# A change to a kernel

A Trainium2 kernel in Tile for eight cores. Each change is traced through the code before it is run; then its result is given, and at the end why.

## The inputs

From the reference program:

~~~python
D_MODEL = 1024
BATCH = 1
SEQ = 2048
DEPTH = 1
N_META = 16
D_MIX = D_MODEL
D_CONV = D_MIX // 2
CONV_WIDTH = 31
GLA_HEADS = 4
GLA_DV = (D_MIX - D_CONV) // GLA_HEADS
GLA_DK = GLA_DV // 2
GLA_GATE_RANK = 16
GLA_TAU = 16.0
CHUNK = 64
D_FF = 4 * D_MODEL
LN_EPS = 1e-5
DEEPNORM_ALPHA = (2.0 * DEPTH) ** 0.25
DEEPNORM_BETA = (8.0 * DEPTH) ** -0.25
SPLIT_SIZES = (D_CONV, D_CONV,
               GLA_HEADS * GLA_DK, GLA_HEADS * GLA_DK,
               GLA_HEADS * GLA_DV, GLA_HEADS * GLA_DV,
               GLA_GATE_RANK)
D_IN = sum(SPLIT_SIZES)
SPLIT_IDX = tuple(int(i) for i in np.cumsum(SPLIT_SIZES)[:-1])
kernel_name = "hymba_conformer_gla_deepnorm"
_first_inputs = setup_float32
_narrow_inputs = setup_float32
~~~

The reference program's inputs, by name, type and shape, before any split over the cores:

~~~text
x: bfloat16 [1, 2048, 1024]
meta_tokens: bfloat16 [16, 1024]
ln_in_g: bfloat16 [1024]
ln_in_b: bfloat16 [1024]
w_in: bfloat16 [1, 1024, 2576]
conv_w: bfloat16 [1, 31, 512]
conv_b: bfloat16 [1, 512]
conv_ln_g: bfloat16 [1, 512]
conv_ln_b: bfloat16 [1, 512]
gate_up: bfloat16 [1, 16, 256]
gate_bias: bfloat16 [1, 256]
gla_norm_g: bfloat16 [1, 128]
w_out: bfloat16 [1, 1024, 1024]
ln1_g: bfloat16 [1, 1024]
ln1_b: bfloat16 [1, 1024]
w_ff1: bfloat16 [1, 1024, 4096]
w_ff2: bfloat16 [1, 4096, 1024]
ln2_g: bfloat16 [1, 1024]
ln2_b: bfloat16 [1, 1024]
~~~

## The kernel

This version passes the check below.

~~~python
import numpy as np
import ml_dtypes
from concourse import mybir, bass
from concourse.libnrt import PhysicalAddress, get_dma_mask_from_physical, logical_to_physical_core_id
F32 = mybir.dt.float32
BF = mybir.dt.bfloat16
U16 = mybir.dt.uint16
AF = mybir.ActivationFunctionType
OP = mybir.AluOpType
ET = mybir.EngineType
ALPHA = 2.0 ** 0.25
EPS = 1e-5
GROUPS = [list(range(8))]
KT = 8
TOK = 256
HALO = 32
NT = TOK + HALO
def input_shard_spec():
    return {}
def _tables():
    ident = np.eye(128, dtype=np.float32)
    s = np.arange(128)[:, None]
    c = np.arange(128)[None, :]
    mask = ((s // 64 == c // 64) & (s <= c)).astype(np.float32)
    stack = (np.arange(128)[:, None] % 32 == np.arange(32)[None, :]).astype(np.float32)
    consts = np.concatenate([ident, mask, stack], axis=1).astype(ml_dtypes.bfloat16)
    percore = np.zeros((8, 30), np.float32)
    for r in range(8):
        percore[r, 0] = 1.0 if r == 0 else 0.0
        percore[r, 1] = 0.0 if r == 0 else 1.0
        for p in range(2):
            for j in range(7):
                percore[r, 2 + 7 * p + j] = 1.0 if j < r else 0.0
                percore[r, 16 + 7 * p + j] = 0.0 if j < r else 1.0
    return consts, percore
def kernel(tc, ins, outs):
    nc = tc.nc
    out = outs[0][0]
    consts_np, percore_np = _tables()
    consts_d = nc.inline_tensor(consts_np, name="consts_tab")
    percore_d = nc.inline_tensor(percore_np, name="percore_tab")
    pid = nc.partition_id()
    x = ins["x"][0]
    w_in = ins["w_in"][0].rearrange("(k p) c -> p k c", p=128)
    w_out = ins["w_out"][0].rearrange("(k p) c -> p k c", p=128)
    w1 = ins["w_ff1"][0].rearrange("(k p) c -> p k c", p=128)
    w2 = ins["w_ff2"][0].rearrange("(f p) c -> p f c", p=128)
    from contextlib import ExitStack
    with ExitStack() as es:
        P = es.enter_context(tc.tile_pool(name="p", bufs=1))
        W = es.enter_context(tc.tile_pool(name="w", bufs=1))
        T = es.enter_context(tc.tile_pool(name="t", bufs=2))
        E_cm = tc.tile_pool(name="e", bufs=1)
        E = E_cm.__enter__()
        PS = es.enter_context(tc.tile_pool(name="ps", bufs=8, space=bass.MemoryType.PSUM))
        es.enter_context(tc.manual_schedule())
        def ps(shape, dt=F32):
            return PS.tile(shape, dt, tag="ps", name="ps")
        V, A, G, M = nc.vector, nc.scalar, nc.gpsimd, nc.tensor
        xt = [E.tile([128, 1024], BF, name=f"x{t}", tag=("vt", "yb")[t]) for t in range(2)]
        xh = E.tile([48, 1024], BF, name="xh", tag="xh_osq")
        consts = P.tile([128, 288], BF, name="consts")
        pc = P.tile([128, 30], F32, name="pc")
        vrow = E.tile([18, 128], BF, name="vrow")
        cw = E.tile([32, 512], BF, name="cw")
        gup = E.tile([16, 256], BF, name="gup")
        vrowb = E.tile([32, 128], BF, name="vrowb")
        warm = P.tile([128, 512], BF, name="warm")
        V.memset(warm[:], 1.0)
        row = lambda ap: ap.rearrange("(r f) -> r f", f=128)
        nc.sync.dma_start(xt[0][:], x[bass.ds(pid * TOK, 128), :])
        nc.scalar.dma_start(xt[1][:], x[bass.ds(pid * TOK + 128, 128), :])
        hoff = (pid * TOK + 2048 - 32) % 2048
        nc.sync.dma_start(xh[0:32, :], x[bass.ds(hoff, 32), :])
        nc.scalar.dma_start(consts[:], consts_d[:, :])
        nc.sync.dma_start(xh[32:48, :], ins["meta_tokens"][:, :])
        nc.scalar.dma_start(vrow[0:8, :], row(ins["ln_in_g"]))
        nc.sync.dma_start(vrow[8:16, :], row(ins["ln_in_b"]))
        nc.scalar.dma_start(vrow[16:18, :], row(ins["gate_bias"][0]))
        nc.sync.dma_start(gup[:], ins["gate_up"][0])
        nc.scalar.dma_start(pc[:], percore_d[bass.ds(pid, 1), :].partition_broadcast(128))
        V.memset(cw[:], 0.0)
        voff = {"ln_in_g": 0, "ln_in_b": 8, "gate_bias": 16, "conv_b": 18, "conv_ln_g": 22, "conv_ln_b": 26, "gla_norm_g": 30, "ln1_g": 31, "ln1_b": 39}
        nvec = 29
        wg = W.tile([128, 8, 16], BF, name="wg")
        wk = W.tile([128, 8, 256], BF, name="wk")
        wv = W.tile([128, 8, 512], BF, name="wv", tag="w8", bufs=6)
        wcv = W.tile([128, 8, 512], BF, name="wcv", tag="w8", bufs=6)
        wcg = W.tile([128, 8, 512], BF, name="wcg", tag="w8", bufs=6)
        wq = W.tile([128, 8, 256], BF, name="wq")
        wr = W.tile([128, 8, 512], BF, name="wr", tag="w8", bufs=6)
        nc.sync.dma_start(wk[:], w_in[:, :, 1280:1536])
        nc.sync.dma_start(wg[:], w_in[:, :, 2560:2576])
        nc.sync.dma_start(wv[:], w_in[:, :, 1536:2048])
        nc.sync.dma_start(cw[0:31, :], ins["conv_w"][0])
        nc.sync.dma_start(wcg[:], w_in[:, :, 512:1024])
        nc.sync.dma_start(vrowb[0:4, :], row(ins["conv_b"][0]))
        nc.sync.dma_start(wcv[:], w_in[:, :, 0:512])
        nc.sync.dma_start(vrowb[4:8, :], row(ins["conv_ln_g"][0]))
        nc.sync.dma_start(vrowb[8:12, :], row(ins["conv_ln_b"][0]))
        nc.sync.dma_start(vrowb[12:13, :], row(ins["gla_norm_g"][0]))
        nc.sync.dma_start(vrowb[13:21, :], row(ins["ln1_g"][0]))
        nc.sync.dma_start(vrowb[21:29, :], row(ins["ln1_b"][0]))
        nc.sync.dma_start(wq[:], w_in[:, :, 1024:1280])
        nc.sync.dma_start(wr[:], w_in[:, :, 2048:2560])
        wo = [W.tile([128, 4, 1024], BF, name=f"wo{i}", tag="w8", bufs=6) for i in range(2)]
        for i in range(2):
            nc.sync.dma_start(wo[i][:], w_out[:, 4 * i:4 * i + 4, :])
        ident = consts[:, 0:128]
        stack = consts[:, 256:288]
        amask = consts[:, 128:256].bitcast(U16)
        nhalf = P.tile([128, 1], F32, name="nhalf")
        G.memset(nhalf[:], -0.5)
        epst = P.tile([128, 1], F32, name="epst")
        G.memset(epst[:], EPS)
        onese = E.tile([128, 32], BF, name="onese")
        G.memset(onese[:], 1.0 / 128)
        onesc = E.tile([128, 128], BF, name="onesc")
        G.memset(onesc[:], 1.0 / 512)
        ones1 = E.tile([128, 128], BF, name="ones1")
        G.memset(ones1[:], 1.0)
        rst = E.tile([128, NT], F32, name="rst")
        G.memset(rst[:], 1.0)
        for c in (0, 16, 32, 96, 160, 224):
            G.memset(rst[:, c:c + 1], 0.0)
        kdm4 = E.tile([128, 2, 4, 32], BF, name="kdm4")
        G.memset(kdm4[:], 0.0)
        AT = [E.tile([128, 4, 128], BF, name=f"AT{h}") for h in range(2)]
        for h in range(2):
            G.memset(AT[h][:], 0.0)
        gsc = E.tile([128, 2, 7], F32, name="gsc")
        G.memset(gsc[:], 0.0)
        gini = E.tile([128, 2, 7], F32, name="gini")
        G.memset(gini[:], 0.0)
        G.memset(gini[:, :, 0:1], 1.0)
        A.activation(epst[:], nhalf[:], AF.Softplus)
        def rstd(ve, n, w=1):
            rs = T.tile([128, w], F32, name=f"rs{w}", bufs=4)
            G.tensor_tensor(out=rs[:n], in0=ve, in1=nhalf[:n].to_broadcast([n, w]), op=OP.pow)
            return rs
        def ln_stats(srcs, n):
            st = T.tile([128, 2, 6], F32, name="st", bufs=4)
            for i, s_ in enumerate(srcs):
                V.bn_stats(st[:n, i, :], s_)
            mv = T.tile([128, 2], F32, name="mv", bufs=4)
            V.bn_aggr(mv[:n], st[:n])
            ve = T.tile([128, 1], F32, name="ve", bufs=4)
            V.tensor_scalar(out=ve[:n], in0=mv[:n, 1:2], scalar1=EPS, scalar2=None, op0=OP.add)
            return mv, rstd(ve[:n], n)
        pwarm = ps([128, 512])
        for _ in range(13):
            M.matmul(pwarm[:], lhsT=warm[:, 0:128], rhs=warm[:], start=True, stop=True)
        sT = E.tile([128, 8, NT], BF, name="sT")
        xn = [E.tile([128, 1024], BF, name=f"xn{t}", tag=f"xn{t}") for t in range(2)]
        xnh = E.tile([48, 1024], BF, name="xnh", tag="xnh_co")
        vec = P.tile([128, 48], F32, name="vec")
        ngb = P.tile([128, 2], F32, name="ngb")
        def vcol(n, i):
            return vec[:, voff[n] + i:voff[n] + i + 1]
        hsum = T.tile([48, 1], F32, name="hsum")
        hmu = T.tile([48, 1], F32, name="hmu")
        hsq = T.tile([48, 1], F32, name="hsq")
        A.activation(xnh[:], xh[:], AF.Copy, accum_out=hsum[:])
        A.activation(hmu[:], hsum[:], AF.Copy, scale=-1.0 / 1024)
        A.activation(xnh[:], xh[:], AF.Square, bias=hmu[:], accum_out=hsq[:])
        mv0, rs0 = ln_stats([xt[0][:, 0:512], xt[0][:, 512:1024]], 128)
        mv1, rs1 = ln_stats([xt[1][:, 0:512], xt[1][:, 512:1024]], 128)
        V.tensor_scalar(out=xn[0][:], in0=xt[0][:], scalar1=mv0[:, 0:1], scalar2=rs0[:], op0=OP.subtract, op1=OP.mult)
        pv = ps([128, 18], BF)
        M.transpose(pv[:], vrow[:], ident[:18, :18])
        V.tensor_copy(vec[:, 0:18], pv[:])
        V.tensor_scalar(out=ngb[:], in0=vec[:, 16:18], scalar1=-1.0, scalar2=None, op0=OP.mult)
        V.tensor_scalar(out=xn[1][:], in0=xt[1][:], scalar1=mv1[:, 0:1], scalar2=rs1[:], op0=OP.subtract, op1=OP.mult)
        hve = T.tile([48, 1], F32, name="hve")
        V.tensor_scalar(out=hve[:], in0=hsq[:], scalar1=1.0 / 1024, scalar2=EPS, op0=OP.mult, op1=OP.add)
        rsh = rstd(hve[:], 48)
        def tr_evac(xsrc, t, g, b, dstf):
            pts = []
            for q4 in range(2):
                pt = ps([128, 4, 128], BF)
                pts.append(pt)
                for j in range(4):
                    k = 4 * q4 + j
                    M.transpose(pt[:, j, :], xsrc[:, k * 128:(k + 1) * 128], ident)
            for j in range(4):
                V.tensor_scalar(out=dstf(j), in0=pts[0][:, j, :], scalar1=vcol(g, j), scalar2=vcol(b, j), op0=OP.mult, op1=OP.add)
                A.activation(dstf(4 + j), pts[1][:, j, :], AF.Identity, bias=vcol(b, 4 + j), scale=vcol(g, 4 + j))
        tr_evac(xn[0], 0, "ln_in_g", "ln_in_b", lambda k: sT[:, k, HALO:HALO + 128])
        V.tensor_scalar(out=xnh[:], in0=xh[:], scalar1=hmu[:], scalar2=rsh[:48], op0=OP.add, op1=OP.mult)
        pth = ps([128, 8, 48], BF)
        for k in range(8):
            M.transpose(pth[:, k, :], xnh[:, k * 128:(k + 1) * 128], ident[:48, :48])
        tr_evac(xn[1], 1, "ln_in_g", "ln_in_b", lambda k: sT[:, k, HALO + 128:NT])
        hT = E.tile([128, 8, 32], BF, name="hT")
        tmpm = E.tile([128, 8, 16], BF, name="tmpm")
        V.tensor_copy(hT[:, :, 0:16], pth[:, :, 0:16])
        V.tensor_scalar(out=tmpm[:], in0=pth[:, :, 32:48], scalar1=pc[:, 0:1], scalar2=None, op0=OP.mult)
        V.scalar_tensor_tensor(out=hT[:, :, 16:32], in0=pth[:, :, 16:32], scalar=pc[:, 1:2], in1=tmpm[:], op0=OP.mult, op1=OP.add)
        V.tensor_tensor(out=hT[:], in0=hT[:], in1=vec[:, 0:8].unsqueeze(2).to_broadcast([128, 8, 32]), op=OP.mult)
        V.tensor_tensor(out=sT[:, :, 0:HALO], in0=hT[:], in1=vec[:, 8:16].unsqueeze(2).to_broadcast([128, 8, 32]), op=OP.add)
        sTa = E.tile([128, 8, TOK], BF, name="sTa")
        def proj(w, c0, m, lo, hi):
            p_ = ps([128, hi - lo])
            for k in range(KT):
                M.matmul(p_[:m, :], lhsT=w[:, k, c0:c0 + m], rhs=sT[:, k, lo:hi], start=(k == 0), stop=(k == KT - 1))
            return p_
        pg = proj(wg, 0, 16, 0, NT)
        gd = E.tile([16, NT], BF, name="gd")
        V.tensor_copy(gd[:], pg[:16, :])
        pk = [proj(wk, 0, 128, 0, NT)]
        eb = E.tile([128, 2, NT], F32, name="eb")
        ke = E.tile([128, 2, NT], BF, name="ke")
        bcs = E.tile([128, 2, NT], F32, name="bcs")
        kd = E.tile([128, 2, TOK], BF, name="kd")
        sps = []
        for p in range(2):
            pz = ps([128, NT])
            M.matmul(pz[:], lhsT=gup[:, p * 128:(p + 1) * 128], rhs=gd[:], start=True, stop=True)
            sp = E.tile([128, NT], F32, name="sp", bufs=2)
            A.activation(sp[:], pz[:], AF.Softplus, bias=ngb[:, p:p + 1], scale=-1.0)
            sps.append(sp)
        A.activation(epst[:], nhalf[:], AF.Exp)
        pk.append(proj(wk, 128, 128, 0, NT))
        vt = E.tile([128, 2, 512], BF, name="vt", tag="vt")
        vm = E.tile([128, 512], BF, name="vm")
        def vproj(t):
            p_ = ps([128, 512])
            for k in range(KT):
                M.matmul(p_[:], lhsT=sT[:, k, HALO + t * 128:HALO + (t + 1) * 128], rhs=wv[:, k, :], start=(k == 0), stop=(k == KT - 1))
            return p_
        for p in range(2):
            V.tensor_tensor_scan(bcs[:, p, :], rst[:], sps[p][:], 0.0, OP.mult, OP.add)
        pv0 = vproj(0)
        enb = [E.tile([128, NT], F32, name="enb", bufs=2) for _ in range(2)]
        for p in range(2):
            A.activation(enb[p][:], bcs[:, p, :], AF.Exp, scale=1.0 / 16)
            A.activation(eb[:, p, :], bcs[:, p, :], AF.Exp, scale=-1.0 / 16)
        for p in range(2):
            V.tensor_tensor(out=ke[:, p, :], in0=pk[p][:], in1=enb[p][:], op=OP.mult)
            for n in range(4):
                e = HALO + 64 * (n + 1)
                V.tensor_scalar(out=kd[:, p, 64 * n:64 * (n + 1)], in0=ke[:, p, e - 64:e], scalar1=eb[:, p, e - 1:e], scalar2=None, op0=OP.mult)
            V.tensor_scalar(out=kdm4[:, p, :, 16:32], in0=ke[:, p, 16:32].unsqueeze(1).to_broadcast([128, 4, 16]),
                            scalar1=eb[:, p, 31:32], scalar2=pc[:, 0:1], op0=OP.mult, op1=OP.mult)
        A.activation(vt[:, 0, :], pv0[:], AF.Copy)
        pv1 = vproj(1)
        pvm = ps([128, 512])
        for k in range(KT):
            g = k % 4
            M.matmul(pvm[32 * g:32 * g + 32, :], lhsT=sT[:, k, 0:32], rhs=wv[:, k, :], start=(k < 4), stop=(k >= 4), tile_position=(0, 32 * g))
        A.activation(vt[:, 1, :], pv1[:], AF.Copy)
        A.activation(vm[:], pvm[:], AF.Copy)
        pcw = ps([128, 4, 32], BF)
        for ct in range(4):
            M.transpose(pcw[:, ct, :], cw[:, ct * 128:(ct + 1) * 128], ident[:32, :32])
        cwT = E.tile([128, 4, 32], BF, name="cwT")
        A.activation(cwT[:], pcw[:], AF.Copy)
        dg = E.tile([128, 4, 32, 32], BF, name="dg", tag="dg")
        for ct in range(4):
            G.tensor_tensor(out=dg[:, ct], in0=cwT[:, ct].unsqueeze(2).to_broadcast([128, 32, 32]),
                            in1=stack.unsqueeze(1).to_broadcast([128, 32, 32]), op=OP.mult)
        hc = E.tile([128, 4, NT], BF, name="hc")
        def conv_in(ct):
            pgt = proj(wcg, ct * 128, 128, 0, NT)
            th = E.tile([128, NT], BF, name="th", bufs=2)
            A.activation(th[:], pgt[:], AF.Tanh, scale=0.5)
            pvl = proj(wcv, ct * 128, 128, 0, NT)
            tv = E.tile([128, NT], BF, name="tv", bufs=2)
            A.activation(tv[:], pvl[:], AF.Copy, scale=0.5)
            return th, tv
        def conv_gate(ct, thv):
            th, tv = thv
            V.scalar_tensor_tensor(out=hc[:, ct, :], in0=th[:], scalar=1.0, in1=tv[:], op0=OP.add, op1=OP.mult)
            V.tensor_scalar(out=hc[:, ct, 0:16], in0=hc[:, ct, 0:16], scalar1=pc[:, 1:2], scalar2=None, op0=OP.mult)
        kdt = E.tile([128, 2, 2, 128], BF, name="kdt")
        kdmt = E.tile([128, 2, 128], BF, name="kdmt")
        Pn = E.tile([128, 5, 2], F32, name="Pn")
        V.memset(Pn[:, 0, :], 1.0)
        ptk = ps([128, 2, 3, 128], BF)
        for p in range(2):
            for t in range(2):
                M.transpose(ptk[:, p, t, :], kd[:, p, t * 128:(t + 1) * 128], ident)
            M.transpose(ptk[:, p, 2, :], kdm4[:, p].rearrange("q a b -> q (a b)"), ident)
        V.tensor_copy(kdmt[:], ptk[:, :, 2, :])
        for p in range(2):
            V.tensor_copy(kdt[:, p], ptk[:, p, 0:2, :])
        thv0 = conv_in(0)
        dsm = ps([128, 2, 128])
        for p in range(2):
            for hh in range(2):
                h = 2 * p + hh
                M.matmul(dsm[64 * hh:64 * hh + 64, p, :], lhsT=kdmt[:, p, 64 * hh:64 * hh + 64], rhs=vm[:, h * 128:(h + 1) * 128], start=True, stop=True)
        dsp = [ps([128, 2, 2, 128]) for _ in range(2)]
        for t in range(2):
            for p in range(2):
                for hf in range(2):
                    for hh in range(2):
                        h = 2 * p + hh
                        M.matmul(dsp[hf][64 * hh:64 * hh + 64, t, p, :], lhsT=kdt[64 * hf:64 * hf + 64, p, t, 64 * hh:64 * hh + 64],
                                 rhs=vt[64 * hf:64 * hf + 64, t, h * 128:(h + 1) * 128], start=True, stop=True)
        for n in range(4):
            e = HALO + 64 * (n + 1)
            G.tensor_tensor(out=Pn[:, n + 1, :], in0=Pn[:, n, :], in1=eb[:, :, e - 1], op=OP.mult)
        Sl = E.tile([128, 4, 2, 128], F32, name="Sl")
        pay = E.tile([128, 260], U16, name="pay")
        allp = E.tile([128, 8, 260], U16, name="allp")
        V.tensor_copy(Sl[:, 0], dsm[:])
        for n in range(4):
            e = HALO + 64 * (n + 1)
            for p in range(2):
                dst = Sl[:, n + 1, p, :] if n < 3 else pay[:, p * 128:(p + 1) * 128].bitcast(BF)
                V.scalar_tensor_tensor(out=dst, in0=Sl[:, n, p, :], scalar=eb[:, p, e - 1:e], in1=dsp[n % 2][:, n // 2, p, :], op0=OP.mult, op1=OP.add)
        G.tensor_copy(pay[:, 256:260].bitcast(F32), Pn[:, 4, :])
        with tc.collective(replica_groups=GROUPS, shared_outs=[allp[:]], sems=1) as cc:
            inc = cc.remote_dma_broadcast_einops(allp[:], pay[:], remote_sem=cc.sems[0], repeat="R p f -> S p R f")
            cc.wait_inc(cc.sems[0], inc, acquire=[allp[:]])
        gate_d = P.tile([1, 8], U16, name="gate_d")
        nc.sync.dma_start(gate_d[:], allp[0:1, 0, 0:8])
        w1t = []
        for i in range(3):
            t_ = W.tile([128, 8, 1024], BF, name=f"w1_{i}", tag="w16", bufs=3)
            for q in range(2):
                nc.sync.dma_start(t_[:, 4 * q:4 * q + 4, :], w1[:, 4 * q:4 * q + 4, i * 1024:(i + 1) * 1024])
            w1t.append(t_)
        conv_gate(0, thv0)
        conv_gate(1, conv_in(1))
        conv_gate(2, conv_in(2))
        pvb = ps([128, 32], BF)
        M.transpose(pvb[:, :nvec], vrowb[:nvec, :], ident[:nvec, :nvec])
        V.tensor_copy(vec[:, 18:18 + nvec], pvb[:, :nvec])
        conv_gate(3, conv_in(3))
        qe = E.tile([128, 2, TOK], BF, name="qe")
        for p in range(2):
            pq = proj(wq, p * 128, 128, HALO, NT)
            V.scalar_tensor_tensor(out=qe[:, p, :], in0=pq[:], scalar=0.125, in1=eb[:, p, HALO:NT], op0=OP.mult, op1=OP.mult)
        yb = E.tile([128, 4, TOK], BF, name="yb", tag="yb")
        def conv_mm(ct):
            pb = [ps([128, TOK]) for _ in range(4)]
            for m in range(8):
                for i in range(4):
                    for j in range(4):
                        tap = 4 * m + j
                        if tap == 31:
                            continue
                        last = 7 if j < 3 else 6
                        M.matmul(pb[i][32 * j:32 * j + 32, :], lhsT=dg[32 * i:32 * i + 32, ct, tap, :], rhs=hc[32 * i:32 * i + 32, ct, tap + 2:tap + 2 + TOK],
                                 start=(m == 0), stop=(m == last), tile_position=(32 * i, 32 * j))
            cp = E.tile([128, 4, TOK], BF, name="cp", bufs=2)
            for i in range(4):
                if i % 2:
                    A.activation(cp[:, i, :], pb[i][:], AF.Copy)
                else:
                    V.tensor_copy(cp[:, i, :], pb[i][:])
            return cp
        def conv_sum(ct, cp):
            py = ps([128, TOK])
            for i in range(4):
                M.matmul(py[32 * i:32 * i + 32, :], lhsT=stack, rhs=cp[:, i, :], start=True, stop=True, tile_position=(0, 32 * i))
            A.activation(yb[:, ct, :], py[:], AF.Identity, bias=vcol("conv_b", ct))
        def scores(hh):
            pa = ps([128, 4, 128])
            for t in range(2):
                for p in range(2):
                    M.matmul(pa[:, 2 * t + p, :], lhsT=ke[64 * hh:64 * hh + 64, p, HALO + t * 128:HALO + (t + 1) * 128],
                             rhs=qe[64 * hh:64 * hh + 64, p, t * 128:(t + 1) * 128], start=True, stop=True)
            V.copy_predicated(AT[hh][:], amask.unsqueeze(1).to_broadcast([128, 4, 128]), pa[:])
        cps = [None] * 4
        cps[0] = conv_mm(0)
        cps[1] = conv_mm(1)
        scores(0)
        scores(1)
        conv_sum(0, cps[0])
        cps[2] = conv_mm(2)
        conv_sum(1, cps[1])
        cps[3] = conv_mm(3)
        conv_sum(2, cps[2])
        allD = allp[:, 0:7, 256:260].bitcast(F32).rearrange("q j p -> q p j")
        Dm = E.tile([128, 2, 7], F32, name="Dm")
        mj = pc[:, 2:16].rearrange("q (p j) -> q p j", p=2)
        V.tensor_tensor(out=Dm[:], in0=allD, in1=mj, op=OP.mult)
        V.tensor_tensor(out=Dm[:], in0=Dm[:], in1=pc[:, 16:30].rearrange("q (p j) -> q p j", p=2), op=OP.add)
        V.tensor_copy(gsc[:, :, 1:7], Dm[:, :, 6:0:-1])
        wj = E.tile([128, 2, 7], F32, name="wj")
        V.tensor_tensor_scan(wj[:].rearrange("q p j -> q (p j)"), gsc[:].rearrange("q p j -> q (p j)"), gini[:].rearrange("q p j -> q (p j)"), 0.0, OP.mult, OP.add)
        V.tensor_tensor(out=wj[:], in0=wj[:], in1=mj[:, :, ::-1], op=OP.mult)
        wdg = E.tile([128, 2, 7, 128], BF, name="wdg")
        for j in range(7):
            V.tensor_scalar(out=wdg[:, 0, j, :], in0=ident, scalar1=wj[:, 0, 6 - j:7 - j], scalar2=None, op0=OP.mult)
            A.activation(wdg[:, 1, j, :], ident, AF.Copy, scale=wj[:, 1, 6 - j:7 - j])
        sr = E.tile([128, 4, TOK], BF, name="sr")
        def rproj(h):
            pr = proj(wr, h * 128, 128, HALO, NT)
            A.activation(sr[:, h, :], pr[:], AF.Silu)
        rproj(0)
        conv_sum(3, cps[3])
        pS = ps([128, 2, 128])
        for p in range(2):
            for j in range(7):
                M.matmul(pS[:, p, :], lhsT=wdg[:, p, j, :], rhs=allp[:, j, p * 128:(p + 1) * 128].bitcast(BF), start=(j == 0), stop=(j == 6))
        rproj(1)
        Sb = E.tile([128, 4, 2, 128], BF, name="Sb")
        for n in range(4):
            for p in range(2):
                V.scalar_tensor_tensor(out=Sb[:, n, p, :], in0=pS[:, p, :], scalar=Pn[:, n, p:p + 1], in1=Sl[:, n, p, :], op0=OP.mult, op1=OP.add)
        pmean = ps([128, TOK])
        for ct in range(4):
            M.matmul(pmean[:], lhsT=onesc[:], rhs=yb[:, ct, :], start=(ct == 0), stop=(ct == 3))
        yc = E.tile([128, 4, TOK], BF, name="yc", tag="xn0")
        ysq = E.tile([128, 4, TOK], BF, name="ysq", tag="xn1")
        for ct in range(4):
            V.tensor_tensor(out=yc[:, ct, :], in0=yb[:, ct, :], in1=pmean[:], op=OP.subtract)
            A.activation(ysq[:, ct, :], yc[:, ct, :], AF.Square)
        rproj(2)
        rproj(3)
        pvr = ps([128, 2])
        for t in range(2):
            for ct in range(4):
                M.matmul(pvr[:, t:t + 1], lhsT=ysq[:, ct, t * 128:(t + 1) * 128], rhs=onesc[:, 0:1], start=(t == 0 and ct == 0), stop=(ct == 3), skip_group_check=True)
        crs = E.tile([128, 2], F32, name="crs")
        V.tensor_scalar(out=crs[:], in0=pvr[:], scalar1=EPS, scalar2=None, op0=OP.add)
        crp = rstd(crs[:], 128, 2)
        V.tensor_scalar(out=sTa[:], in0=sT[:, :, HALO:NT], scalar1=ALPHA, scalar2=None, op0=OP.mult)
        cdg = E.tile([128, 2, 128], BF, name="cdg")
        for t in range(2):
            V.tensor_scalar(out=cdg[:, t, :], in0=ident, scalar1=crp[:, t:t + 1], scalar2=None, op0=OP.mult)
        osq = E.tile([128, 2, 4, 128], BF, name="osq", tag="xh_osq")
        og = E.tile([128, 2, 4, 128], F32, name="og", tag="dg")
        go = E.tile([128, 2, 4, 128], BF, name="go")
        def attn_mm(t):
            po = [ps([128, 2, 128]) for _ in range(2)]
            for hh in range(2):
                for p in range(2):
                    M.matmul(po[hh][:, p, :], lhsT=vt[:, t, (2 * p + hh) * 128:(2 * p + hh + 1) * 128], rhs=AT[hh][:, 2 * t + p, :],
                             start=(p == 0), stop=False, skip_group_check=True)
            for c in range(2):
                n = 2 * t + c
                for p in range(2):
                    for hh in range(2):
                        M.matmul(po[hh][:, p, c * 64:(c + 1) * 64], lhsT=Sb[64 * hh:64 * hh + 64, n, p, :], rhs=qe[64 * hh:64 * hh + 64, p, n * 64:(n + 1) * 64],
                                 start=False, stop=True, skip_group_check=True)
            return po
        def attn_sq(t, po):
            for hh in range(2):
                A.activation(osq[:, t, 2 * hh:2 * hh + 2, :], po[hh][:], AF.Square)
        def attn_og(t, po):
            for hh in range(2):
                V.scalar_tensor_tensor(out=og[:, t, 2 * hh:2 * hh + 2, :], in0=po[hh][:], scalar=vcol("gla_norm_g", 0),
                                       in1=sr[:].rearrange("q (p h) c -> q h p c", h=2)[:, hh, :, t * 128:(t + 1) * 128], op0=OP.mult, op1=OP.mult)
        def rms_mm(t):
            pss = ps([128, 4])
            for c in range(4):
                M.matmul(pss[:, c:c + 1], lhsT=osq[:, t, c, :], rhs=onese[:, 0:1], start=True, stop=True, skip_group_check=True)
            return pss
        def rms_pow(pss):
            gve = T.tile([128, 4], F32, name="gve")
            V.tensor_scalar(out=gve[:], in0=pss[:], scalar1=EPS, scalar2=None, op0=OP.add)
            return rstd(gve[:], 128, 4)
        def rms_dg(grs):
            gdg = T.tile([128, 4, 128], BF, name="gdg")
            for c in range(4):
                V.tensor_scalar(out=gdg[:, c, :], in0=ident, scalar1=grs[:, c:c + 1], scalar2=None, op0=OP.mult)
            return gdg
        def gout(t, gdg):
            pb = ps([128, 4, 128])
            M.matmul(pb[:], lhsT=ones1[:], rhs=gdg[:], start=True, stop=True)
            V.tensor_tensor(out=go[:, t], in0=og[:, t], in1=pb[:], op=OP.mult)
        def residual(pm, src, t):
            for k in range(KT):
                M.matmul(pm[k // 4][:, (k % 4) * 128:(k % 4 + 1) * 128], lhsT=src[:, k, t * 128:(t + 1) * 128], rhs=ident,
                         start=(k % 4 == 0), stop=False, skip_group_check=True)
        def mix0(t):
            r_ = [ps([128, 512]) for _ in range(2)]
            residual(r_, sTa, t)
            return r_
        def mix1(t):
            for k in range(4):
                for hf in range(2):
                    M.matmul(pm[t][hf][:], lhsT=co[:, k, t * 128:(t + 1) * 128], rhs=wo[0][:, k, hf * 512:(hf + 1) * 512], start=False, stop=False, skip_group_check=True)
        def mix2(t):
            for hf in range(2):
                for k in range(4):
                    M.matmul(pm[t][hf][:], lhsT=go[:, t, 2 * (k % 2) + k // 2, :], rhs=wo[1][:, k, hf * 512:(hf + 1) * 512], start=False, stop=(k == 3), skip_group_check=True)
        s1T = P.tile([128, 8, TOK], BF, name="s1T")
        s1Ta = P.tile([128, 8, TOK], BF, name="s1Ta")
        def ln1(t):
            mv, rs = ln_stats([pm[t][0][:], pm[t][1][:]], 128)
            nb = T.tile([128, 1], F32, name="nb")
            V.tensor_scalar(out=nb[:], in0=mv[:, 0:1], scalar1=rs[:], scalar2=-1.0, op0=OP.mult, op1=OP.mult)
            sn = T.tile([128, 1024], BF, name="sn")
            V.tensor_scalar(out=sn[:, 0:512], in0=pm[t][0][:], scalar1=mv[:, 0:1], scalar2=rs[:], op0=OP.subtract, op1=OP.mult)
            A.activation(sn[:, 512:1024], pm[t][1][:], AF.Identity, bias=nb[:], scale=rs[:])
            return sn
        po0 = attn_mm(0)
        attn_sq(0, po0)
        attn_og(0, po0)
        pcr = ps([128, TOK])
        for t in range(2):
            M.matmul(pcr[:, t * 128:(t + 1) * 128], lhsT=ones1[:], rhs=cdg[:, t, :], start=True, stop=True)
        po1 = attn_mm(1)
        pss0 = rms_mm(0)
        grs0 = rms_pow(pss0)
        co = E.tile([128, 4, TOK], BF, name="co", tag="xnh_co")
        for ct in range(4):
            V.tensor_tensor(out=yc[:, ct, :], in0=yc[:, ct, :], in1=pcr[:], op=OP.mult)
            A.activation(co[:, ct, :], yc[:, ct, :], AF.Silu, bias=vcol("conv_ln_b", ct), scale=vcol("conv_ln_g", ct))
        pm = [mix0(0)]
        gdg0 = rms_dg(grs0)
        attn_sq(1, po1)
        attn_og(1, po1)
        mix1(0)
        gout(0, gdg0)
        pss1 = rms_mm(1)
        gdg1 = rms_dg(rms_pow(pss1))
        pm.append(mix0(1))
        mix2(0)
        mix1(1)
        gout(1, gdg1)
        sn0 = ln1(0)
        mix2(1)
        tr_evac(sn0, 0, "ln1_g", "ln1_b", lambda k: s1T[:, k, 0:128])
        sn1 = ln1(1)
        E_cm.__exit__(None, None, None)
        F = es.enter_context(tc.tile_pool(name="f", bufs=1, reuse_waits="tile"))
        w1_3 = F.tile([128, 8, 1024], BF, name="w1_3")
        for q in range(2):
            nc.sync.dma_start(w1_3[:, 4 * q:4 * q + 4, :], w1[:, 4 * q:4 * q + 4, 3072:4096])
        w1t.append(w1_3)
        w2t = []
        for i in range(6):
            t_ = W.tile([128, 4, 1024], BF, name=f"w2_{i}", tag="w8", bufs=6)
            nc.sync.dma_start(t_[:], w2[:, 4 * i:4 * i + 4, :])
            w2t.append(t_)
        for i in range(6, 8):
            t_ = F.tile([128, 4, 1024], BF, name=f"w2_{i}")
            nc.sync.dma_start(t_[:], w2[:, 4 * i:4 * i + 4, :])
            w2t.append(t_)
        g2b = F.tile([128, 1024], BF, name="g2b")
        b2b = F.tile([128, 1024], BF, name="b2b")
        nc.sync.dma_start(g2b[:], ins["ln2_g"][0:1, :].partition_broadcast(128))
        nc.sync.dma_start(b2b[:], ins["ln2_b"][0:1, :].partition_broadcast(128))
        hf_ = F.tile([128, 32, TOK], BF, name="hff")
        def ff1(m, lo, hi):
            p_ = ps([128, hi - lo])
            for k in range(KT):
                M.matmul(p_[:], lhsT=w1t[m // 8][:, k, (m % 8) * 128:(m % 8 + 1) * 128], rhs=s1T[:, k, lo:hi], start=(k == 0), stop=(k == KT - 1))
            r = T.tile([128, TOK], BF, name="rl", bufs=3)
            A.activation(r[:, :hi - lo], p_[:], AF.Relu)
            return r
        def ffsq(m, lo, hi, r):
            V.tensor_tensor(out=hf_[:, m, lo:hi], in0=r[:, :hi - lo], in1=r[:, :hi - lo], op=OP.mult)
        PRE = 8
        for m in range(PRE):
            ffsq(m, 0, 128, ff1(m, 0, 128))
        tr_evac(sn1, 1, "ln1_g", "ln1_b", lambda k: s1T[:, k, 128:256])
        for m in range(PRE):
            ffsq(m, 128, 256, ff1(m, 128, 256))
        V.tensor_scalar(out=s1Ta[:], in0=s1T[:], scalar1=ALPHA, scalar2=None, op0=OP.mult)
        for m in range(PRE, 32):
            ffsq(m, 0, 256, ff1(m, 0, 256))
        yt = [F.tile([128, 1024], BF, name=f"y{t}") for t in range(2)]
        gat = [W.tile([128, 7, 1024], BF, name=f"gat{t}", tag="w16", bufs=3) for t in range(2)]
        oview = out.rearrange("(r t p) d -> t p r d", p=128, t=2)
        HV = [slice(0, 512), slice(512, 1024)]
        def ff2(t):
            pf = [ps([128, 512]) for _ in range(2)]
            residual(pf, s1Ta, t)
            for hf in range(2):
                for f in range(32):
                    M.matmul(pf[hf][:], lhsT=hf_[:, f, t * 128:(t + 1) * 128], rhs=w2t[f // 4][:, f % 4, HV[hf]], start=False, stop=(f == 31), skip_group_check=True)
            mv, rs = ln_stats([pf[0][:], pf[1][:]], 128)
            yn = T.tile([128, 1024], F32, name="yn", bufs=1)
            V.scalar_tensor_tensor(out=yn[:, HV[0]], in0=pf[0][:], scalar=mv[:, 0:1], in1=g2b[:, HV[0]], op0=OP.subtract, op1=OP.mult)
            nb = T.tile([128, 1], F32, name="nb")
            V.tensor_scalar(out=nb[:], in0=mv[:, 0:1], scalar1=rs[:], scalar2=-1.0, op0=OP.mult, op1=OP.mult)
            y2 = T.tile([128, 512], BF, name="y2", bufs=1)
            A.activation(y2[:], pf[1][:], AF.Identity, bias=nb[:], scale=rs[:])
            V.scalar_tensor_tensor(out=yt[t][:, HV[0]], in0=yn[:, HV[0]], scalar=rs[:], in1=b2b[:, HV[0]], op0=OP.mult, op1=OP.add)
            V.tensor_tensor(out=y2[:], in0=y2[:], in1=g2b[:, HV[1]], op=OP.mult)
            V.tensor_tensor(out=yt[t][:, HV[1]], in0=y2[:], in1=b2b[:, HV[1]], op=OP.add)
        with tc.collective(replica_groups=GROUPS, shared_outs=[gat[0][:], gat[1][:]], sems=4) as cc:
            for t in range(2):
                ff2(t)
                for arm in tc.SwitchCoreId([ET.Pool, ET.SP], n=128):
                    rank = arm.logical % 8
                    dst = logical_to_physical_core_id(arm.logical - rank, arm.node_id_4, trn_type="TRN2")
                    if rank == 0:
                        tot = 0
                        for r in range(1, 8):
                            src = logical_to_physical_core_id(arm.logical + r, arm.node_id_4, trn_type="TRN2")
                            tot += bin(get_dma_mask_from_physical(src, dst)).count("1")
                        if t == 0:
                            cc.wait_entry_barrier(synchronizes=[gat[0][:], gat[1][:]])
                        nc.sync.dma_start(oview[t, :, 0, :], yt[t][:])
                        for hf in range(2):
                            cc.wait_inc(cc.sems[2 * t + hf], tot, acquire=[gat[t][:, :, HV[hf]]])
                            nc.sync.dma_start(oview[t, :, 1:, HV[hf]], gat[t][:, :, HV[hf]])
                    else:
                        mask = get_dma_mask_from_physical(arm.pa.phys, dst)
                        pa_ = PhysicalAddress.from_phys(dst, node_id=arm.node_id_4)
                        for hf in range(2):
                            cc.remote_dma(gat[t][:, rank - 1, HV[hf]], yt[t][:, HV[hf]], remote_sem=cc.sems[2 * t + hf], pid=pa_.pnc, routing_id=pa_.rid, dma_engine_mask=mask)
~~~

## The check

Each version is built for the chip and then run in the instruction-level simulator with its race detector on. The run must end, and the outputs must be finite and agree with the reference within bounds. A version can fail by a data race, a semaphore race, a deadlock, NaN or inf, wrong values, a read of memory that it has not written, or a refusal by the build. The simulator fills memory that was never written with NaN and refuses most reads of bytes that still belong to an earlier tile. Tile gives a tile its slot at its first write; tiles of one tag take their slots in the order in which the code first writes them, while other ready work may be reordered; a deadlock over slots is found when the kernel is built. The race detector takes semaphore waits and drains, with what follows from them, as order. Queue order serves between TensorE's matmuls and transposes, except in the row-tile case below; on another engine it does not order a compute instruction's write after an earlier compute instruction's read, whatever the distance. It also counts as data races, when nothing orders them, two engines on one PSUM bank and 32-partition quadrant, reads included; two matmuls from different row tiles of one tiling mode into one bank and quadrant; and two Pool instructions in which different Q7 cores both read or both write the same 16 partitions, the cores being counted from each operand's start partition. A wait on an engine's compute instruction covers its earlier compute instructions. Most reads of SBUF or PSUM bytes last written under another tensor's name are refused, padding included.

## Change 1, to the kernel above

~~~diff
--- before.py
+++ after.py
@@ -32,13 +32,19 @@
             for j in range(7):
                 percore[r, 2 + 7 * p + j] = 1.0 if j < r else 0.0
                 percore[r, 16 + 7 * p + j] = 0.0 if j < r else 1.0
-    return consts, percore
+    selh = np.zeros((8, 48, 32), np.float32)
+    for r in range(8):
+        for i in range(16):
+            selh[r, i, i] = 1.0
+            selh[r, 32 + i if r == 0 else 16 + i, 16 + i] = 1.0
+    return consts, percore, selh.reshape(384, 32).astype(ml_dtypes.bfloat16)
 def kernel(tc, ins, outs):
     nc = tc.nc
     out = outs[0][0]
-    consts_np, percore_np = _tables()
+    consts_np, percore_np, selh_np = _tables()
     consts_d = nc.inline_tensor(consts_np, name="consts_tab")
     percore_d = nc.inline_tensor(percore_np, name="percore_tab")
+    selh_d = nc.inline_tensor(selh_np, name="selh_tab")
     pid = nc.partition_id()
     x = ins["x"][0]
     w_in = ins["w_in"][0].rearrange("(k p) c -> p k c", p=128)
@@ -78,6 +84,8 @@
         nc.sync.dma_start(vrow[8:16, :], row(ins["ln_in_b"]))
         nc.scalar.dma_start(vrow[16:18, :], row(ins["gate_bias"][0]))
         nc.sync.dma_start(gup[:], ins["gate_up"][0])
+        selh = E.tile([48, 32], BF, name="selh")
+        nc.sync.dma_start(selh[:], selh_d[bass.ds(pid * 48, 48), :])
         nc.scalar.dma_start(pc[:], percore_d[bass.ds(pid, 1), :].partition_broadcast(128))
         V.memset(cw[:], 0.0)
         voff = {"ln_in_g": 0, "ln_in_b": 8, "gate_bias": 16, "conv_b": 18, "conv_ln_g": 22, "conv_ln_b": 26, "gla_norm_g": 30, "ln1_g": 31, "ln1_b": 39}
@@ -91,8 +99,8 @@
         wr = W.tile([128, 8, 512], BF, name="wr", tag="w8", bufs=6)
         nc.sync.dma_start(wk[:], w_in[:, :, 1280:1536])
         nc.sync.dma_start(wg[:], w_in[:, :, 2560:2576])
+        nc.scalar.dma_start(cw[0:31, :], ins["conv_w"][0])
         nc.sync.dma_start(wv[:], w_in[:, :, 1536:2048])
-        nc.sync.dma_start(cw[0:31, :], ins["conv_w"][0])
         nc.sync.dma_start(wcg[:], w_in[:, :, 512:1024])
         nc.sync.dma_start(vrowb[0:4, :], row(ins["conv_b"][0]))
         nc.sync.dma_start(wcv[:], w_in[:, :, 0:512])
@@ -185,20 +193,32 @@
             for j in range(4):
                 V.tensor_scalar(out=dstf(j), in0=pts[0][:, j, :], scalar1=vcol(g, j), scalar2=vcol(b, j), op0=OP.mult, op1=OP.add)
                 A.activation(dstf(4 + j), pts[1][:, j, :], AF.Identity, bias=vcol(b, 4 + j), scale=vcol(g, 4 + j))
+        def keep_warm(n):
+            for _ in range(n):
+                M.matmul(pwarm[:], lhsT=warm[:, 0:128], rhs=warm[:], start=True, stop=True)
         tr_evac(xn[0], 0, "ln_in_g", "ln_in_b", lambda k: sT[:, k, HALO:HALO + 128])
+        keep_warm(2)
+        tr_evac(xn[1], 1, "ln_in_g", "ln_in_b", lambda k: sT[:, k, HALO + 128:NT])
         V.tensor_scalar(out=xnh[:], in0=xh[:], scalar1=hmu[:], scalar2=rsh[:48], op0=OP.add, op1=OP.mult)
-        pth = ps([128, 8, 48], BF)
+        keep_warm(3)
+        pth = ps([128, 8, 32])
         for k in range(8):
-            M.transpose(pth[:, k, :], xnh[:, k * 128:(k + 1) * 128], ident[:48, :48])
-        tr_evac(xn[1], 1, "ln_in_g", "ln_in_b", lambda k: sT[:, k, HALO + 128:NT])
+            M.matmul(pth[:, k, :], lhsT=xnh[:, k * 128:(k + 1) * 128], rhs=selh[:], start=True, stop=True)
+        keep_warm(4)
         hT = E.tile([128, 8, 32], BF, name="hT")
-        tmpm = E.tile([128, 8, 16], BF, name="tmpm")
-        V.tensor_copy(hT[:, :, 0:16], pth[:, :, 0:16])
-        V.tensor_scalar(out=tmpm[:], in0=pth[:, :, 32:48], scalar1=pc[:, 0:1], scalar2=None, op0=OP.mult)
-        V.scalar_tensor_tensor(out=hT[:, :, 16:32], in0=pth[:, :, 16:32], scalar=pc[:, 1:2], in1=tmpm[:], op0=OP.mult, op1=OP.add)
-        V.tensor_tensor(out=hT[:], in0=hT[:], in1=vec[:, 0:8].unsqueeze(2).to_broadcast([128, 8, 32]), op=OP.mult)
+        V.tensor_tensor(out=hT[:], in0=pth[:], in1=vec[:, 0:8].unsqueeze(2).to_broadcast([128, 8, 32]), op=OP.mult)
         V.tensor_tensor(out=sT[:, :, 0:HALO], in0=hT[:], in1=vec[:, 8:16].unsqueeze(2).to_broadcast([128, 8, 32]), op=OP.add)
         sTa = E.tile([128, 8, TOK], BF, name="sTa")
+        pwt = ps([128, 16, 32])
+        for c in range(16):
+            M.matmul(pwt[:, c, :], lhsT=cw[:, c * 32:(c + 1) * 32].unsqueeze(1).to_broadcast([32, 4, 32]), rhs=ident[:32, :32], start=True, stop=True)
+        wt4 = E.tile([128, 16, 8], BF, name="wt4")
+        for j in range(4):
+            A.activation(wt4[32 * j:32 * j + 32], pwt[32 * j:32 * j + 32, :, j::4], AF.Copy)
+        dg = E.tile([128, 16, 8, 32], BF, name="dg", tag="dg")
+        for ct in range(4):
+            G.tensor_tensor(out=dg[:, 4 * ct:4 * ct + 4], in0=wt4[:, 4 * ct:4 * ct + 4].unsqueeze(3).to_broadcast([128, 4, 8, 32]),
+                            in1=stack.unsqueeze(1).unsqueeze(1).to_broadcast([128, 4, 8, 32]), op=OP.mult)
         def proj(w, c0, m, lo, hi):
             p_ = ps([128, hi - lo])
             for k in range(KT):
@@ -250,16 +270,8 @@
             M.matmul(pvm[32 * g:32 * g + 32, :], lhsT=sT[:, k, 0:32], rhs=wv[:, k, :], start=(k < 4), stop=(k >= 4), tile_position=(0, 32 * g))
         A.activation(vt[:, 1, :], pv1[:], AF.Copy)
         A.activation(vm[:], pvm[:], AF.Copy)
-        pcw = ps([128, 4, 32], BF)
-        for ct in range(4):
-            M.transpose(pcw[:, ct, :], cw[:, ct * 128:(ct + 1) * 128], ident[:32, :32])
-        cwT = E.tile([128, 4, 32], BF, name="cwT")
-        A.activation(cwT[:], pcw[:], AF.Copy)
-        dg = E.tile([128, 4, 32, 32], BF, name="dg", tag="dg")
-        for ct in range(4):
-            G.tensor_tensor(out=dg[:, ct], in0=cwT[:, ct].unsqueeze(2).to_broadcast([128, 32, 32]),
-                            in1=stack.unsqueeze(1).to_broadcast([128, 32, 32]), op=OP.mult)
-        hc = E.tile([128, 4, NT], BF, name="hc")
+        hc = E.tile([128, 4, NT + 2], BF, name="hc")
+        V.memset(hc[:, :, NT:NT + 2], 0.0)
         def conv_in(ct):
             pgt = proj(wcg, ct * 128, 128, 0, NT)
             th = E.tile([128, NT], BF, name="th", bufs=2)
@@ -270,7 +282,7 @@
             return th, tv
         def conv_gate(ct, thv):
             th, tv = thv
-            V.scalar_tensor_tensor(out=hc[:, ct, :], in0=th[:], scalar=1.0, in1=tv[:], op0=OP.add, op1=OP.mult)
+            V.scalar_tensor_tensor(out=hc[:, ct, 0:NT], in0=th[:], scalar=1.0, in1=tv[:], op0=OP.add, op1=OP.mult)
             V.tensor_scalar(out=hc[:, ct, 0:16], in0=hc[:, ct, 0:16], scalar1=pc[:, 1:2], scalar2=None, op0=OP.mult)
         kdt = E.tile([128, 2, 2, 128], BF, name="kdt")
         kdmt = E.tile([128, 2, 128], BF, name="kdmt")
@@ -300,7 +312,7 @@
                                  rhs=vt[64 * hf:64 * hf + 64, t, h * 128:(h + 1) * 128], start=True, stop=True)
         for n in range(4):
             e = HALO + 64 * (n + 1)
-            G.tensor_tensor(out=Pn[:, n + 1, :], in0=Pn[:, n, :], in1=eb[:, :, e - 1], op=OP.mult)
+            V.tensor_tensor(out=Pn[:, n + 1, :], in0=Pn[:, n, :], in1=eb[:, :, e - 1], op=OP.mult)
         Sl = E.tile([128, 4, 2, 128], F32, name="Sl")
         pay = E.tile([128, 260], U16, name="pay")
         allp = E.tile([128, 8, 260], U16, name="allp")
@@ -310,7 +322,7 @@
             for p in range(2):
                 dst = Sl[:, n + 1, p, :] if n < 3 else pay[:, p * 128:(p + 1) * 128].bitcast(BF)
                 V.scalar_tensor_tensor(out=dst, in0=Sl[:, n, p, :], scalar=eb[:, p, e - 1:e], in1=dsp[n % 2][:, n // 2, p, :], op0=OP.mult, op1=OP.add)
-        G.tensor_copy(pay[:, 256:260].bitcast(F32), Pn[:, 4, :])
+        V.tensor_copy(pay[:, 256:260].bitcast(F32), Pn[:, 4, :])
         with tc.collective(replica_groups=GROUPS, shared_outs=[allp[:]], sems=1) as cc:
             inc = cc.remote_dma_broadcast_einops(allp[:], pay[:], remote_sem=cc.sems[0], repeat="R p f -> S p R f")
             cc.wait_inc(cc.sems[0], inc, acquire=[allp[:]])
@@ -322,41 +334,48 @@
             for q in range(2):
                 nc.sync.dma_start(t_[:, 4 * q:4 * q + 4, :], w1[:, 4 * q:4 * q + 4, i * 1024:(i + 1) * 1024])
             w1t.append(t_)
+        yb = E.tile([128, 4, TOK], BF, name="yb", tag="yb")
+        NQ = 284
+        def conv_rep(ct):
+            hc4 = E.tile([128, 4, NQ], BF, name="hc4", bufs=4)
+            for i in range(4):
+                pb = ps([128, NQ])
+                for j in range(4):
+                    M.matmul(pb[32 * j:32 * j + 32, :], lhsT=ident[32 * i:32 * i + 32, 32 * i:32 * i + 32], rhs=hc[32 * i:32 * i + 32, ct, 2 + j:2 + j + NQ],
+                             start=True, stop=True, tile_position=(32 * i, 32 * j))
+                if i % 2:
+                    A.activation(hc4[:, i, :], pb[:], AF.Copy)
+                else:
+                    V.tensor_copy(hc4[:, i, :], pb[:])
+            return hc4
+        def conv_mm(ct, hc4):
+            py = ps([128, TOK])
+            for m in range(8):
+                for i in range(4):
+                    M.matmul(py[32 * i:32 * i + 32, :], lhsT=dg[:, 4 * ct + i, m, :], rhs=hc4[:, i, 4 * m:4 * m + TOK], start=(m == 0), stop=(m == 7), tile_position=(0, 32 * i))
+            A.activation(yb[:, ct, :], py[:], AF.Identity, bias=vcol("conv_b", ct))
+        h4 = [None] * 4
         conv_gate(0, thv0)
-        conv_gate(1, conv_in(1))
-        conv_gate(2, conv_in(2))
+        thv1 = conv_in(1)
+        h4[0] = conv_rep(0)
+        conv_gate(1, thv1)
+        thv2 = conv_in(2)
+        h4[1] = conv_rep(1)
+        conv_gate(2, thv2)
         pvb = ps([128, 32], BF)
         M.transpose(pvb[:, :nvec], vrowb[:nvec, :], ident[:nvec, :nvec])
         V.tensor_copy(vec[:, 18:18 + nvec], pvb[:, :nvec])
-        conv_gate(3, conv_in(3))
+        thv3 = conv_in(3)
+        h4[2] = conv_rep(2)
+        conv_gate(3, thv3)
+        A.activation(epst[:], nhalf[:], AF.Silu)
         qe = E.tile([128, 2, TOK], BF, name="qe")
-        for p in range(2):
+        def qproj(p):
             pq = proj(wq, p * 128, 128, HALO, NT)
             V.scalar_tensor_tensor(out=qe[:, p, :], in0=pq[:], scalar=0.125, in1=eb[:, p, HALO:NT], op0=OP.mult, op1=OP.mult)
-        yb = E.tile([128, 4, TOK], BF, name="yb", tag="yb")
-        def conv_mm(ct):
-            pb = [ps([128, TOK]) for _ in range(4)]
-            for m in range(8):
-                for i in range(4):
-                    for j in range(4):
-                        tap = 4 * m + j
-                        if tap == 31:
-                            continue
-                        last = 7 if j < 3 else 6
-                        M.matmul(pb[i][32 * j:32 * j + 32, :], lhsT=dg[32 * i:32 * i + 32, ct, tap, :], rhs=hc[32 * i:32 * i + 32, ct, tap + 2:tap + 2 + TOK],
-                                 start=(m == 0), stop=(m == last), tile_position=(32 * i, 32 * j))
-            cp = E.tile([128, 4, TOK], BF, name="cp", bufs=2)
-            for i in range(4):
-                if i % 2:
-                    A.activation(cp[:, i, :], pb[i][:], AF.Copy)
-                else:
-                    V.tensor_copy(cp[:, i, :], pb[i][:])
-            return cp
-        def conv_sum(ct, cp):
-            py = ps([128, TOK])
-            for i in range(4):
-                M.matmul(py[32 * i:32 * i + 32, :], lhsT=stack, rhs=cp[:, i, :], start=True, stop=True, tile_position=(0, 32 * i))
-            A.activation(yb[:, ct, :], py[:], AF.Identity, bias=vcol("conv_b", ct))
+        qproj(0)
+        h4[3] = conv_rep(3)
+        qproj(1)
         def scores(hh):
             pa = ps([128, 4, 128])
             for t in range(2):
@@ -364,16 +383,10 @@
                     M.matmul(pa[:, 2 * t + p, :], lhsT=ke[64 * hh:64 * hh + 64, p, HALO + t * 128:HALO + (t + 1) * 128],
                              rhs=qe[64 * hh:64 * hh + 64, p, t * 128:(t + 1) * 128], start=True, stop=True)
             V.copy_predicated(AT[hh][:], amask.unsqueeze(1).to_broadcast([128, 4, 128]), pa[:])
-        cps = [None] * 4
-        cps[0] = conv_mm(0)
-        cps[1] = conv_mm(1)
+        conv_mm(0, h4[0])
+        conv_mm(1, h4[1])
         scores(0)
         scores(1)
-        conv_sum(0, cps[0])
-        cps[2] = conv_mm(2)
-        conv_sum(1, cps[1])
-        cps[3] = conv_mm(3)
-        conv_sum(2, cps[2])
         allD = allp[:, 0:7, 256:260].bitcast(F32).rearrange("q j p -> q p j")
         Dm = E.tile([128, 2, 7], F32, name="Dm")
         mj = pc[:, 2:16].rearrange("q (p j) -> q p j", p=2)
@@ -386,13 +399,17 @@
         wdg = E.tile([128, 2, 7, 128], BF, name="wdg")
         for j in range(7):
             V.tensor_scalar(out=wdg[:, 0, j, :], in0=ident, scalar1=wj[:, 0, 6 - j:7 - j], scalar2=None, op0=OP.mult)
-            A.activation(wdg[:, 1, j, :], ident, AF.Copy, scale=wj[:, 1, 6 - j:7 - j])
+            if j < 3:
+                V.tensor_scalar(out=wdg[:, 1, j, :], in0=ident, scalar1=wj[:, 1, 6 - j:7 - j], scalar2=None, op0=OP.mult)
+            else:
+                A.activation(wdg[:, 1, j, :], ident, AF.Copy, scale=wj[:, 1, 6 - j:7 - j])
         sr = E.tile([128, 4, TOK], BF, name="sr")
         def rproj(h):
             pr = proj(wr, h * 128, 128, HALO, NT)
             A.activation(sr[:, h, :], pr[:], AF.Silu)
+        conv_mm(2, h4[2])
+        conv_mm(3, h4[3])
         rproj(0)
-        conv_sum(3, cps[3])
         pS = ps([128, 2, 128])
         for p in range(2):
             for j in range(7):
@@ -513,8 +530,8 @@
         gdg1 = rms_dg(rms_pow(pss1))
         pm.append(mix0(1))
         mix2(0)
+        gout(1, gdg1)
         mix1(1)
-        gout(1, gdg1)
         sn0 = ln1(0)
         mix2(1)
         tr_evac(sn0, 0, "ln1_g", "ln1_b", lambda k: s1T[:, k, 0:128])
~~~

### Trace

1. The diff, in order.
- `_tables` adds `selh`, [8,48,32], stored as [384,32] bf16.
- A new E tile `selh` [48,32] is loaded on sync at `pid * 48`.
- The `cw` load moves to the scalar queue.
- `keep_warm` adds matmuls into `pwarm`. The second `tr_evac` comes before the halo work, `pth` becomes F32 [128,8,32] by selection matmul, and `tmpm` goes.
- `pwt` (PSUM), `wt4`, and `dg` as [128,16,8,32] are built earlier; `pcw` and `cwT` go.
- `hc` grows to NT+2 columns with a memset tail.
- The `Pn` products and the `pay` tail move from G to V.
- `conv_rep` with `hc4` (bufs=4) and a new `conv_mm` replace the old conv; `cp` (bufs=2) and `conv_sum` go.
- A Silu on `epst`, a split `qproj`, some `wdg` scaling moved to V, reordered convs, and `gout(1)` before `mix1(1)`.

2. Halo selection. For r=0, output column 16+i takes row 32+i (meta); for r>0 it takes row 16+i. The old blend with `pc[:,0:1]` and `pc[:,1:2]` gave the same. Are all 48 rows of `xnh` finite, since 0·NaN is NaN? `xh[0:32]` and `xh[32:48]` are both loaded, and `xnh` is rewritten whole from `xh`. `selh` slices run 0..47 to 336..383 of 384 rows. `pth` takes 8·32·4 = 1024 B, one bank. Each k has its own start and no accumulation, so clearing the bank's bits loses nothing. The `hT` product has only one PSUM input. Values agree.

3. Does `keep_warm` hold a slot too long? `ps` order: pwarm 1, pv 2, the first tr_evac 3 and 4, the second 5 and 6, pth 7, pwt 8, pg 9. The last `keep_warm(4)` precedes `pwt`, so slot 1 can come free before `pg` needs a slot. Nobody reads `pwarm`, and its writers are all TensorE with the same full row tile.

4. `pwt`: 16·32·4 = 2048 B, exactly one bank. Stationary `cw[:, c*32:(c+1)*32]` is repeated four times, giving 128 columns, K=32: partition 32j+ch, column tap holds cw[tap, 32c+ch]. Row 31 of `cw` is zero from `V.memset(cw[:], 0.0)`, written before the DMA fills rows 0..30; they overlap on one tile, so Tile orders them although the queue changed. ACT reads `j::4`, eight taps, into `wt4[32*j:32*j+32]`: element m is tap 4m+j. The starts 0, 32, 64 and 96 are element-aligned and on quadrants. The Pool product has SBUF operands only, as GpSimd requires, with three free dims. `dg` stays 16·8·32·2 = 8192 B; `og` takes the tag only after the convs.

5. `conv_rep` bounds. j=0 reads hc columns 2..285, j=3 reads 5..288, inside 290. Columns 288 and 289 come from `V.memset(hc[:, :, NT:NT + 2], 0.0)`. Quadrant j of `hc4[:, i]` holds hc[32i+o, ct, 2+j+n]. In `conv_mm`, m=0 reads 0..255, m=3 reads 12..267, m=7 reads 28..283, inside 284. The product is cw[4m+j] times hc at 2+4m+j+t, the old indexing. Tap 31 has weight zero on finite data.

6. Do row tiles collide in one bank? In `conv_rep` each i has a fresh `pb`, whose four matmuls use `(32*i, 32*j)`: one row tile, four quadrants. In `conv_mm` row is always 0, columns 32i. For these tiles a slot changes row tile only after ACT or V has read the old tile, and that read waits for its matmuls. Accumulation chains for different i lie in different quadrants, so their first_mm bits are independent.

7. PSUM slots onward. pg 9, pk 10, pz 11 and 12, second pk 13, pv0 14, pv1 15, pvm 16, ptk 17, conv_in(0) 18 and 19, dsm 20, dsp 21 and 22, conv_in(1) 23 and 24, conv_rep(0) 25 to 28, conv_in(2) 29 and 30. Tiles 28, 29 and 30 need free slots, which dsm and dsp can give: the `Sl` ops that read them precede `conv_gate(0)` on V and need nothing later from PE. No cycle follows.

8. `Pn` on V: `V.memset(Pn[:, 0, :], 1.0)` precedes it, and reads of Pn[:, n] after writes get Tile's waits. The `pay` tail starts at byte 512, aligned for F32, and the broadcast reads `pay` after it. `gout(1)` needs `gdg1` and `og`, both already issued.

9. Space. Growth is hc4 4·2272 = 9088, wt4 256, selh 64, hc 16; removed cp 4096, cwT 256, tmpm 256. Net +4816 B. Is there room? Bytes per partition:
- P: 576+120+1024+16+4+4+192+8+4096+4096 = 10136.
- W: wg 256, wk 4096, wq 4096, w8 6·8192 = 49152, w16 3·16384 = 49152; 106752.
- T: statistics and small columns 424 (rs1, rs2, rs4, st, mv, ve, halo columns, gve, nb), gdg 2048, sn 4096, rl 1536, yn 4096, y2 1024; 13224.

10. E, live beside those three.
- vt, yb, xh_osq 6144; vrow, cw, gup, vrowb, selh 2112; ones tiles 576; rst 1152; kdm4 512; AT 2048; gsc, gini 112: 12656.
- sT 4608; xn0, xn1, xnh_co 6144; hT 512; sTa 4096; wt4 256; dg 8192; gd 576: 37040.
- eb 2304, ke 1152, bcs 2304, kd 1024, sp 2304, vm 1024, enb 2304, hc 2320, th and tv 2304: 54080.
- kdt, kdmt 1536; Pn 40; Sl 4096; pay 520; allp 4160; qe 1024; hc4 9088: 74544.
- Dm, wj 112; wdg 3584; sr, Sb 4096; crs 8; cdg 512; go 2048: 84904.

11. Total: 10136+106752+13224+84904 = 215016 B before padding. The Trainium skill gives 224 KiB active per partition less 16 KiB of descriptor scratch, about 208 KiB, or about 212,800 B. The sum is about 2,200 B over. Before the change it was 210200 B, about 2,600 B under, consistent with the passing kernel. Could F matter instead? F holds 16384+16384+4096+16384+4096 = 57344, below E, and opens after `E_cm.__exit__`. Tags do not rescue E: `hc4` has its own tag with four slots. The printed lines do not show whether the pool charges all of T while E is open; `yn`, `y2` and `rl` are first written later, but T is opened before E and outlives it.

12. Weighing. Indices, banks, slot order and waits all close. The riskiest new access, the tail read of `hc` at column 288, is closed by its memset. What remains is space: four `hc4` slots carry the pools past the stated room, certain on every schedule if pools reserve all their tags. The forecast is a refusal by the build, with doubt over the exact limit and how T is charged.

Verdict before the run: the build refuses it (chance of passing: 35 in 100).

### Result

The version was refused by the build.

~~~text
AssertionError: matmul: the stationary operand (lhsT) lowers to [[512, 32], [0, 4], [1, 32]], which must be a [K, M] pattern with exactly one free dimension (got 3 dims including the partition dim); slice or rearrange lhsT so its free dims merge (the compiler back end: "RHS AP can only have one free dimension")
~~~

## Trying a fix

The message prints the `lhsT` pattern `[[512, 32], [0, 4], [1, 32]]`: 32 partitions of a 512-column row, a repeat of 4 with step 0, and 32 adjacent columns. That is `cw[:, c * 32:(c + 1) * 32].unsqueeze(1).to_broadcast([32, 4, 32])`, which change 1 added for `pwt`. Steps 0 and 1 cannot merge, so the stationary operand has two free dimensions where the build allows one. Step 4 checked the 128 resulting columns but not this form. With the reads into `wt4` left as they are, a repair must still put the same 32 by 32 block on all four quadrants of `pwt`. A replicated SBUF copy with a tag of its own would take 4096 B more per partition, beside the space concern of step 11. Four matmuls with the plain slice, one per column tile, take none. The other added stationary operands (`keep_warm`, `selh` product, `conv_rep`, `conv_mm`) have one free dimension.

~~~diff
--- before.py
+++ after.py
@@ -212,5 +212,6 @@
         pwt = ps([128, 16, 32])
         for c in range(16):
-            M.matmul(pwt[:, c, :], lhsT=cw[:, c * 32:(c + 1) * 32].unsqueeze(1).to_broadcast([32, 4, 32]), rhs=ident[:32, :32], start=True, stop=True)
+            for j in range(4):
+                M.matmul(pwt[32 * j:32 * j + 32, c, :], lhsT=cw[:, c * 32:(c + 1) * 32], rhs=ident[:32, :32], start=True, stop=True, tile_position=(0, 32 * j))
         wt4 = E.tile([128, 16, 8], BF, name="wt4")
         for j in range(4):
~~~

Each stationary operand is now 32 by 32 with one free dimension, and every quadrant of `pwt` receives the same block that `wt4` reads. All 64 matmuls use row tile 0 and nothing accumulates, so neither a row-tile race nor cleared bits can hurt. The patch adds no SBUF. The main doubt is the total of step 11, 215016 B against about 212,800 B, which the first refusal may have hidden, since allocation comes after tracing. Chance of passing: 62 in 100.

The patched version was refused by the build.

~~~text
ValueError: Not enough space for pool "e" with 83.03125 kb per partition, max_allocated=0 in MemoryType.SB. There was 79.84375 kb per partition left
Pool allocated at kernel.py:60
~~~

### A second try, on top of the first

The first fault is gone: the stationary operand is accepted, and the space fault it hid now shows. Pool "e" needs 83.03125 kb, which is 85024 B, and 79.84375 kb, or 81760 B, is left, so it is 3264 B over. Step 10 counted 84904 B for E; likely the other 120 B are padding. The largest addition of change 1 is `hc4`, four slots of 4·284·2 = 2272 B, 9088 B. All four are held at once, because `conv_rep(3)` comes before `conv_mm(0)`, so `bufs=3` would close a cycle, besides saving too little. The tags `xn0` and `xn1` are idle between the transposes of `xn` and the first writes of `yc` and `ysq`. Placing two `hc4` tiles there grows each tag from 2048 B to 2272 B and drops two slots: 4544 - 448 = 4096 B saved, with no reordering.

~~~diff
--- before.py
+++ after.py
@@ -339,5 +339,5 @@
         NQ = 284
         def conv_rep(ct):
-            hc4 = E.tile([128, 4, NQ], BF, name="hc4", bufs=4)
+            hc4 = E.tile([128, 4, NQ], BF, name=f"hc4_{ct}", tag=("xn0", "xn1", "hc4a", "hc4b")[ct])
             for i in range(4):
                 pb = ps([128, NQ])
~~~

Pool "e" falls to 85024 - 4096 = 80928 B, 832 B under the 81760 B left, and F needs only 57344 B. The new slot waits point backward: `conv_rep(0)` and `conv_rep(1)` follow the `xn` transposes, while `yc` and `ysq` follow `pmean`, which needs every `conv_mm`. V and A filling one reused slot matches the old `cp`. Each tile is written whole before use. A later fault in the unrun simulation remains the doubt. Chance of passing: 80 in 100.

The patched version passed the check.

The run confirms both repairs together in the check; it was not run on a chip. The patch cures both faults: `pwt` gets the same blocks from legal operands, and pool "e" fits without dropping a slot's content or reordering code. It gives up the single matmul per `c`, now four, and the separate slots of two `hc4` tiles. `bcs`, 2304 B and last read before `conv_rep(0)`, could replace `xn1` as a host; that was not run. Nor was `bufs=3`, and the cycle that the second try gives it is not shown by the printed order: the matmuls of `conv_mm(0)` need `h4[0]`, `dg` and a PSUM slot last used in `conv_rep(2)`, not the copies of `conv_rep(3)`. What rules it out is its saving, 2272 B where 3264 B are missing.

## Why change 1 failed

The rule that decides the first fault comes from the message: lhsT must be a [K, M] pattern with exactly one free dimension. Two dimensions longer than 1 merge only where the outer step equals the inner count times the inner step, here 32·1 = 32, and the broadcast's is 0. The first trip, c = 0, already breaks the rule, on every schedule. Before the change these lines did not exist: the kernel transposed plain slices of `cw`.

The second fault is space. A pool's tags are laid out together, each at its largest tile times its slots, and "e" must fit beside P, W and T, which are open with it. The room left for it agrees with T being charged whole, tiles first written after E closes included: P, W and T come to 130112 B in the trace, and had `rl`, `yn` and `y2` been left out, over 6 KiB more would have remained. Before the change E was 4816 B smaller by the trace's count, and fitted.

On a chip. The build refuses this version, so no program exists and nothing reaches a chip.

The trace in hindsight. The forecast of a refusal was right, and its cause, space, was a real fault, but not the one that the build met first.

Step 4 met the faulty line and counted it right, "repeated four times, giving 128 columns", without testing how those columns lower. Step 12's "What remains is space" is therefore false: the operand shape remained too.

The sum in steps 9 to 11 recounts to 215016 B, about 2,200 over about 212,800. The second run bears out its direction: pool "e" was 3264 B over what was left. The roughly 1,100 B between the two are rounding or room that the trace's count leaves out; 120 of them lie in E itself. The patched version brings the trace's sum to 210920 B, and it passed.

To carry over. When a change feeds a broadcast or rearranged view to a matmul as lhsT, write out its [step, count] list and check that everything after the partition dimension merges into one free dimension; a step of 0 beside a step of 1 does not. A refusal while the code is traced can hide one for space, so keep the space sum open until a run settles it.
